# A change to a kernel

A Trainium2 kernel in raw Bass. Each change is traced through the code before it is run; then its result is given, and at the end why.

## The inputs

From the reference program:

~~~python
D_MODEL = 1024
BATCH = 1
SEQ = 512
DEPTH = 1
D_CONV = D_MODEL
CONV_A_WIDTH = 31
D_RNN = 1536
N_RNN_HEADS = 16
RNN_HEAD_DIM = D_RNN // N_RNN_HEADS
CONV_B_WIDTH = 4
LRU_C = 8.0
D_FF = 4 * D_MODEL
EPS = 1e-6
SPLITS = (D_CONV, D_CONV, D_RNN, D_RNN, D_MODEL, D_MODEL)
D_IN = sum(SPLITS)
DEPTH_2 = 2
N_A_LAYERS = DEPTH_2 // 2
N_B_LAYERS = DEPTH_2 - N_A_LAYERS
HGRN_EXPAND = 128
HGRN_HEADS = D_MODEL // HGRN_EXPAND
HGRN_DK = HGRN_EXPAND
HGRN_DV = D_MODEL // HGRN_HEADS
HGRN_CHUNK = 64
MLA_HEADS = 16
MLA_NOPE = 128
MLA_ROPE = 64
MLA_V = 128
MLA_Q_LORA = 256
MLA_KV_LORA = 256
ROPE_THETA = 10000.0
QBLOCK = 128
D_FF_2 = 4 * D_MODEL
_drawn_inputs = setup_inputs
def setup_inputs(seed=0):
    out = dict(first_inputs(seed))
    for name, value in second_inputs(seed + 1).items():
        if name != "x":
            out[name + "_2"] = value
    return out
def setup_inputs(seed=0):
    import zlib
    import numpy as np
    out = dict(_drawn_inputs(seed))
    spreads = {}
    factors = {'g_mix': 4.281,
     'conv_a_b': 2.858,
     'ln_g': 5.279,
     'ln_b': 6.024,
     'b_rg_a': 8.0,
     'b_rg_x': 8.0,
     'g_mlp': 2.754,
     'hgrn_norm_2': 3.411,
     'hgrn_g_norm_2': 4.615,
     'mla_norm_2': 8.0,
     'mla_q_norm_2': 8.0,
     'kv_in_norm_2': 8.0,
     'kv_norm_2': 8.0,
     'final_norm_2': 8.806,
     'mlp_norm_2': 3.877}
    for name, (base, spread) in spreads.items():
        noise = np.random.default_rng([zlib.crc32(name.encode()), seed]).standard_normal(out[name].shape)
        drawn = base * np.exp(spread * noise) if base else spread * noise
        out[name] = __import__('jax').numpy.asarray(drawn.astype(out[name].dtype))
    for name, factor in factors.items():
        out[name] = (out[name] * factor).astype(out[name].dtype)
    return out
~~~

## The kernel

This version passes the check below. Parts that the changes do not touch are left out, as marked.

~~~python
from contextlib import ExitStack
import numpy as np
import concourse.bass as bass
from concourse import mybir
P = 128
T = 512
TB = T // P
D = 1024
KD = D // P
D_RNN = 1536
RT = D_RNN // P
TAPS_A = 31
# ... lines 13 to 15 left out
NOPE, ROPE = 128, 64
# ... lines 17 to 19 left out
SCALE = float(NOPE + ROPE) ** -0.5
# ... lines 21 to 58 left out
FIRST = {}
_at = 0
for _name, _n in CHUNKS:
    FIRST[_name] = _at
# ... lines 63 to 68 left out
def build_program(nc, a, out):
    ctx = ExitStack()
    with ctx:
        top = [nc.sbuf_base + (-nc.sbuf_base) % 32]
        def place(name, shape, dt, at=None):
            size = int(np.prod(shape[1:])) * (1 if dt == U8 else 4)
            where = top[0] if at is None else at
            if at is None:
                top[0] += size + (-size) % 32
            return nc.alloc_sbuf_tensor_at(name, list(shape), dt, offset=where), where
        def sem(name):
            return ctx.enter_context(nc.semaphore(name))
        raw, _ = place("raw", [P, 2, 2048], F32)
        w_hi, _ = place("w_hi", [P, 2, 2048], F32R)
        w_lo, _ = place("w_lo", [P, 2, 2048], F32R)
        vec, _ = place("vec", [P, N_COLUMNS], F32)
        ident, _ = place("ident", [P, P], F32)
        ones, _ = place("ones", [P, P], F32)
        small, _ = place("small", [P, 128], F32)
        tmp, a_tmp = place("tmp", [P, 4, T], F32)
        rst, a_rst = place("rst", [P, 2, T], F32)
        X, _ = place("X", [P, KD, T], F32)
        XH, a_xh = place("XH", [P, KD, T], F32R)
        XL, _ = place("XL", [P, KD, T], F32R)
        S = top[0]
        TILE = T * 4
        x_tm, _ = place("x_tm", [P, TB, D], F32, S)
        CO, _ = place("CO", [P, KD, T], F32, S)
        MH, _ = place("MH", [P, KD, T], F32R, S)
        V, _ = place("V", [P, RT, T], F32, S + 8 * TILE)
        VGH, _ = place("VGH", [P, RT, T], F32R, S + 8 * TILE)
        G, _ = place("G", [P, RT, T], F32, S + 20 * TILE)
        VGL, _ = place("VGL", [P, RT, T], F32R, S + 20 * TILE)
        XBR_MORE = RT * 4 * 4
        XBR, _ = place("XBR", [P, RT, 4 + T], F32, S + 20 * TILE)
        SBG, _ = place("SBG", [P, KD, T], F32, S + 32 * TILE + XBR_MORE)
        ML, _ = place("ML", [P, KD, T], F32R, S + 32 * TILE + XBR_MORE)
        XHU, _ = place("XHU", [P, KD, T], F32R, S + 8 * TILE)
        XLU, _ = place("XLU", [P, KD, T], F32R, S + 32 * TILE + XBR_MORE)
        GA, _ = place("GA", [P, KD, T], F32, S + 40 * TILE + XBR_MORE)
        M, _ = place("M", [P, KD, T], F32, S + 40 * TILE + XBR_MORE)
        PAD = TAPS_A - 1
        UP, _ = place("UP", [P, 2, PAD + T], F32, a_tmp)
        VH, _ = place("VH", [P, 3, T], F32R, S + 32 * TILE + XBR_MORE)
        VL, _ = place("VL", [P, 3, T], F32R, S + 35 * TILE + XBR_MORE)
# ... lines 114 to 117 left out
        at_end = S + 48 * TILE + XBR_MORE
        FH, _ = place("FH", [P, KD, T], F32R, S)
        FL, _ = place("FL", [P, KD, T], F32R, S + KD * TILE)
        base = S
        OH, _ = place("OH", [P, KD, T], F32R, base)
        OL, _ = place("OL", [P, KD, T], F32R, base + 8 * TILE)
# ... lines 124 to 133 left out
        at_h, made = base + 16 * TILE, []
# ... lines 135 to 139 left out
        AH, _ = place("AH", [P, HEADS_M, T], F32R, a_xh)
        AL, _ = place("AL", [P, HEADS_M, T], F32R, S)
        base = S + 16 * TILE
        KN, _ = place("KN", [P, 4, T], F32, base)
        QN, _ = place("QN", [P, 4, T], F32, base + 4 * TILE)
        VT, _ = place("VT", [P, TB, 512], F32, base + 8 * TILE)
# ... lines 146 to 154 stand in the diff
        neg_t, _ = place("neg_t", [P, P], F32, base + 27 * TILE + 512)
        CKH, _ = place("CKH", [P, 2, T], F32R, base + 28 * TILE)
        CKL, _ = place("CKL", [P, 2, T], F32R, base + 30 * TILE)
        CQH, _ = place("CQH", [P, 2, T], F32R, a_tmp)
        CQL, _ = place("CQL", [P, 2, T], F32R, a_tmp + 2 * TILE)
        CQ, _ = place("CQ", [P, 8, T], F32, S + 8 * TILE)
        CK, _ = place("CK", [P, 8, T], F32, S)
        XH2, _ = place("XH2", [P, KD, T], F32R, base)
        XL2, _ = place("XL2", [P, KD, T], F32R, base + 8 * TILE)
        y_tm, _ = place("y_tm", [P, TB, D], F32, S)
        assert max(at_end, at_h, base + 32 * TILE) <= nc.sbuf_usable_end, (
            max(at_end, at_h, base + 32 * TILE) - nc.sbuf_usable_end)
        ps = ctx.enter_context(nc.psum_tensor("ps", [P, 8, T], F32))
# ... lines 168 to 171 left out
        parts_in = sem("parts_in")
        consts_in = sem("consts_in")
        x_in = [sem(f"x_in_{n}") for n in range(4)]
        ident_in = sem("ident_in")
        out_done = sem("out_done")
        S_ = {}
        def s_(name):
            if name not in S_:
                S_[name] = sem(name)
            return S_[name]
        taken_over = {
# ... lines 183 to 190 stand in the diff
            return s_(taken_over[name][0]), value + taken_over[name][1]
        kinds = {
            "norm": ["n_mix"],
            "scaled": ["n_mlp0", "n_hg", "n_mlp1", "n_mla", "n_kv", "n_mlp2"],
            "small": ["cq", "ckv"],
            "mlp": ["mlp0", "mlp1", "mlp2"],
            "sum": ["wo", "hwo", "mwo"],
        }
        kind_of = {n: kind for kind, stages in kinds.items() for n in stages}
        def signals(n, what):
            if kind_of[n] == "norm":
                return {"sq": TB, "mean": 1, "ln": 1, "inv": 1}.get(what, KD)
            if kind_of[n] == "scaled":
                if what in ("hi", "lo"):
                    return KD
                return 0 if n in ("n_hg", "n_mla") else {"sq": KD, "add": KD - 1, "mean": 1, "ln": 1, "inv": 1}[what]
# ... lines 207 to 218 left out
        def dcol(name, k):
            return vec[:, bass.ds(k + COLUMN[name], 1)]
# ... lines 221 to 230 left out
        class Count:
            def __init__(self, eng, name):
                self.eng, self.sem, self.at = eng, s_(name), 0
            def put(self, instruction):
                instruction.then_inc(self.sem, 1)
                self.at = self.at + 1
                return self.at
            def wait(self, value=None):
                self.eng.wait_ge(self.sem, self.at if value is None else value)
        def inverse_act(act, n, width, dst=None):
            act.activation(rst[:, 0], ps[:, 7], ACT.Ln, bias=col("eps"), scale=1.0 / width).then_inc(sig(n, "ln"), 1)
# ... lines 242 to 244 left out
        def norm_dve(dve, n, gain, between):
            for k in range(KD + 1):
# ... lines 247 to 253 left out
                if k >= 1:
                    dve.wait_ge(*at(n, "hi", k))
                    dve.tensor_tensor(XL[:, k - 1], tmp[:, 2 + (k - 1) % 2], XH[:, k - 1].bitcast(F32),
                                      ALU.subtract).then_inc(sig(n, "lo"), 1)
        def scaled_act(act, n, k, ready, gain, off=0, xh=XH):
            act.wait_ge(*ready)
            act.activation(xh[:, k], X[:, k], ACT.Copy, scale=col(gain, off + k)).then_inc(sig(n, "hi"), 1)
        def square_act(act, n, k):
            if k >= 4:
                act.wait_ge(*at(n, "add", k - 4 + (k == 4)))
# ... lines 264 to 268 left out
        def scaled_dve(dve, n, k, gain, off=0, xh=XH, xl=XL):
            dve.wait_ge(*at(n, "hi", k + 1))
            dve.scalar_tensor_tensor(xl[:, k], X[:, k], col(gain, off + k), xh[:, k].bitcast(F32), ALU.mult,
                                     ALU.subtract).then_inc(sig(n, "lo"), 1)
        def square_dve(dve, n, k):
# ... lines 274 to 276 left out
            if k >= 2:
                dve.wait_ge(*at(n, "add", k - 1))
            dve.tensor_tensor(rst[:, 0], rst[:, 0] if k >= 2 else tmp[:, 0], tmp[:, k % 4], ALU.add)\
                .then_inc(sig(n, "add"), 1)
        def squares_pe(pe, n):
            pe.wait_ge(*at(n, "add", KD - 1))
            pe.matmul(ps[:, 7], ones[:], rst[:, 0], start=True, stop=True).then_inc(sig(n, "mean"), 1)
        block = ctx.enter_context(nc.Block())
        @block.sync
        def _(sp):
            sp.dma_start(ident[:], a["ident"]).then_inc(ident_in, 16)
            sp.dma_start(vec[:], a["vectors"]).then_inc(consts_in, 16)
            def load_x(h):
                cols = slice(h * 256, h * 256 + 256)
                sp.dma_start(x_tm[:, :, cols], a["x"][:, :, cols].rearrange("b (t p) d -> p (b t) d", p=P)).then_inc(x_in[h], 16)
            def slot_free(c):
                sp.wait_ge(lo_done, c + 1)
# ... lines 294 to 301 left out
            def load1(c, s, w, col0, kt):
                slot_free(c)
                v = raw[:, s, 0:kt * P].rearrange("p (k n) -> p k n", k=kt)
                for h in range(2):
                    sp.dma_start(v[:, h * kt // 2:(h + 1) * kt // 2],
                                 w[h * kt * P // 2:(h + 1) * kt * P // 2, bass.ds(col0, P)]
                                 .rearrange("(k p) n -> p k n", p=P)).then_inc(raw_in[s], 16)
# ... lines 309 to 315 left out
            sp.dma_start(ones[:], a["ones"]).then_inc(consts_in, 16)
# ... lines 317 to 326 left out
            with sp.Fori(0, 4) as i:
                for s in range(2):
                    load1(2 * i + c + s, s, a["w_b_out"], i * 256 + P * s, RT)
            sp.wait_ge(s_("lru_done"), 3 + RT)
            sp.dma_start(X[:], x_keep).then_inc(s_("x_back"), 16)
            c = FIRST["ya"]
            with sp.Fori(0, 2) as i:
                for s in range(2):
                    load8(2 * i + c + s, s, a["w_a_out"], i * 512 + 256 * s)
            c = FIRST["wo"]
            with sp.Fori(0, 2) as i:
                for s in range(2):
                    load8(2 * i + c + s, s, a["w_o"], i * 512 + 256 * s)
            def load_mlp(c, up, down):
                with sp.Fori(0, 4) as q:
                    with sp.Fori(0, 2) as i:
                        for s in range(2):
                            load8(8 * q + 2 * i + c + s, s, up, q * Q_FF + i * 512 + 256 * s)
                    with sp.Fori(0, 2) as i:
                        for s in range(2):
                            load8(8 * q + 2 * i + c + 4 + s, s, down, i * 512 + 256 * s, q * Q_FF)
            load_mlp(FIRST["mlp0"], a["w_1"], a["w_2"])
            c = FIRST["hg"]
            with sp.Fori(0, HEADS_H) as h:
                for s, ws in enumerate((("hgrn_w_q_2", "hgrn_w_f_2"), ("hgrn_w_g_2", "hgrn_w_i_2"))):
                    slot_free(2 * h + c + s)
                    sp.sem_inc(s_("slot_seen"), 1)
                    v = raw[:, s].rearrange("p (k n) -> p k n", k=8)
                    for n, w in enumerate(ws):
                        sp.dma_start(v[:, :, n * P:(n + 1) * P],
                                     a[w][:, bass.ds(h * P, P)].rearrange("(k p) n -> p k n", p=P)).then_inc(raw_in[s], 16)
            c = FIRST["hwo"]
            with sp.Fori(0, 2) as i:
                for s in range(2):
                    load8(2 * i + c + s, s, a["hgrn_w_o_2"], i * 512 + 256 * s)
            load_mlp(FIRST["mlp1"], a["mlp_w_up_2"][0], a["mlp_w_down_2"][0])
            c = FIRST["kvq"]
            load8(c, 0, a["mla_w_dq_2"], 0)
            load1(c + 1, 1, a["kv_w_dkv_2"], 0, 8)
            load1(c + 2, 0, a["kv_w_dkv_2"], P, 8)
            slot_free(c + 3)
            v = raw[:, 1, 0:8 * P].rearrange("p (k n) -> p k n", k=8)
            for h in range(2):
                sp.dma_start(v[:, :, h * ROPE:(h + 1) * ROPE],
# ... lines 371 to 396 stand in the diff
            for half in range(2):
                for b, (ready, n) in enumerate((("y_act", 1), ("y_dve", 1), ("y_act", 2), ("y_dve", 2))):
                    sp.wait_ge(s_(ready), 2 * half + n)
                    cols = slice(512 * half, 512 * half + 512)
                    sp.dma_start(out[0, b * P:(b + 1) * P, cols], y_tm[:, b, cols]).then_inc(out_done, 16)
            sp.wait_ge(out_done, 16 * 2 * TB)
        @block.gpsimd
        def _(pool):
            pool.sem_inc(lo_done, 2)
            def split_lo(c, s):
                pool.wait_ge(hi_done, c + 1)
                pool.tensor_tensor(w_lo[:, s], raw[:, s], w_hi[:, s].bitcast(F32), ALU.subtract)\
                    .then_inc(lo_done, 1)
            with pool.Fori(0, N_CHUNKS // 2) as i:
# ... lines 411 to 413 left out
        def _(act):
            def split_hi(c, s):
                act.wait_ge(raw_in[s], 16 * (c - s) + 32)
                act.wait_ge(halves, 2 * c + 2)
                act.activation(w_hi[:, s], raw[:, s], ACT.Copy).then_inc(hi_done, 1)
            split_hi(0, 0)
            act.wait_ge(consts_in, 32)
            act.sem_inc(s_("z_evac"), 4)
            for k in range(KD):
                act.wait_ge(s_("x_turned"), k + 1)
                act.activation(XHU[:, k], ps[:, X_BANKS[k]], ACT.Copy, scale=col("g_mix", k)).then_inc(s_("xu_hi"), 1)
# ... lines 425 to 433 left out
            act.activation(small[:, 100:104], small[:, 96:100], ACT.Ln, bias=col("eps"), scale=1.0 / D)\
                .then_inc(sig(n, "ln"), 1)
            act.wait_ge(*at(n, "ln", 1))
            act.activation(small[:, 104:108], small[:, 100:104], ACT.Exp, scale=-0.5).then_inc(sig(n, "inv"), 1)
            act.wait_ge(s_("lam_abs"), 2)
            act.activation(small[:, 24:36], small[:, 12:24], ACT.Exp, scale=-1.0).then_inc(s_("lam_e"), 1)
# ... lines 440 to 448 left out
            def scaled_hi(ks):
                for k in ks:
                    act.wait_ge(*at("n_mix", "t", k + 1))
                    act.activation(XH[:, k], tmp[:, 2 + k % 2], ACT.Copy).then_inc(sig("n_mix", "hi"), 1)
# ... lines 453 to 463 left out
            def z_act(c, kind, i):
                dst, off, func, bias = KINDS[kind]
                if (kind, i) == ("gb", 0):
                    act.wait_ge(s_("v_done"), RT)
                if kind == "sa":
                    act.wait_ge(s_("u_done"), 2 * i + 2)
# ... lines 470 to 498 left out
            def roots_act(i):
                for j in range(3):
                    act.activation(LR_S[j], LR_S[j], ACT.Sqrt, scale=-1.0).then_inc(s_("lru_s"), 1)
# ... lines 502 to 514 left out
            act.activation(rst[:, 1], ps[:, 7], ACT.Copy, scale=1.0 / D).then_inc(s_("mu_done"), 1)
# ... lines 516 to 524 left out
            act.activation(rst[:, 0], ps[:, 7], ACT.Ln, bias=col("eps"), scale=1.0 / D).then_inc(s_("ln_inv"), 1)
            act.wait_ge(s_("ln_inv"), 1)
            act.activation(rst[:, 1], rst[:, 0], ACT.Exp, scale=-0.5).then_inc(s_("ln_inv"), 1)
# ... lines 528 to 531 left out
            for k in range(KD):
                act.wait_ge(s_("ln_u"), k + 1)
                act.activation(XH[:, k], CO[:, k], ACT.Copy).then_inc(s_("uh_done"), 1)
# ... lines 535 to 537 left out
            for j in range(4):
                split_hi(c + j + 2, j % 2)
                for t in (2 * j, 2 * j + 1):
                    act.wait_ge(s_("m_done"), t + 1)
                    act.activation(MH[:, t], M[:, t], ACT.Copy).then_inc(s_("mh_done"), 1)
# ... lines 543 to 583 left out
            def after_mlp0(k):
                act.wait_ge(*at("mlp0", "dn", 28 + k + 1))
                act.activation(XH[:, k], X[:, k], ACT.Copy, scale=small[:, 48 + k:49 + k]).then_inc(sig("n_hg", "hi"), 1)
# ... lines 587 to 589 left out
                act.activation(tmp[:, 2 + k % 2], X[:, k], ACT.Square, scale=col("g_final", k)).then_inc(s_("f_sq"), 1)
# ... lines 591 to 594 left out
            for n in range(2):
# ... lines 596 to 601 left out
                act.activation(FR[:] if n == 0 else rst[:, 1], rst[:, n], ACT.Exp, scale=-0.5).then_inc(s_("f_r"), 1)
            c = FIRST["hg"]
            def gates_act(h, first=False):
# ... lines 605 to 607 left out
                act.activation(HF[:], HF[:], ACT.Identity, scale=small[:, bass.ds(h + 112, 1)],
                               bias=small[:, bass.ds(h + 88, 1)]).then_inc(s_("hf_f"), 1)
# ... lines 610 to 613 left out
                act.activation(HK[:], HF[:], ACT.Identity, scale=-1.0, bias=ones[:, 0:1]).then_inc(s_("hk_done"), 1)
# ... lines 615 to 635 left out
            def root_out(h):
                act.wait_ge(s_("h_mean"), h + 1)
                act.activation(rst[:, 0], ps[:, 7], ACT.Ln, bias=col("eps"), scale=1.0 / P).then_inc(s_("h_ms"), 1)
                act.wait_ge(s_("h_ms"), h + 2)
                act.activation(rst[:, 1], rst[:, 0], ACT.Exp, scale=-0.5).then_inc(s_("h_inv"), 1)
            def out_act(h):
                act.wait_ge(s_("h_t2"), h + 1)
                act.activation(OH[:, bass.ds(h, 1)], tmp[:, 1:2], ACT.Copy).then_inc(s_("oh_done"), 1)
            def head_act(h, n, more=True, first=False):
# ... lines 645 to 652 left out
                act.activation(HV[:, n].rearrange("p b v -> p (b v)"), ps[:, 5], ACT.Copy).then_inc(s_("h_v"), 1)
                act.wait_ge(s_("h_kt"), h + 1)
                act.activation(HKT[:].rearrange("p b d -> p (b d)"), ps[:, 7, 0:384], ACT.Copy).then_inc(s_("h_kt_c"), 1)
# ... lines 656 to 666 left out
            act.sem_inc(s_("h_ms"), 1)
# ... lines 668 to 678 left out
            act.dma_start(cos_t[:], a["cos"]).then_inc(consts_in, 16)
            act.dma_start(sin_t[:], a["sin"]).then_inc(consts_in, 16)
            act.dma_start(swap_t[:], a["swap"]).then_inc(consts_in, 16)
# ... lines 682 to 686 left out
            c = FIRST["kvq"]
# ... lines 688 to 697 left out
            def small_rest(n, W, hi):
                act.wait_ge(*at(n, "mean", 1))
                inverse_act(act, n, LORA, W[:, 6])
                if n == "ckv":
                    split_hi(c + 5, 1)
                for k in range(2):
                    act.wait_ge(*at(n, "t", k + 1))
                    act.activation(hi[:, k], W[:, 2 + k], ACT.Copy).then_inc(sig(n, "hi"), 1)
            small_squares("cq", CQ)
            split_hi(c + 3, 1)
            small_rest("cq", CQ, CQH)
            split_hi(c + 4, 0)
            act.sem_inc(att("a_exp", 0)[0], 4)
            act.sem_inc(att("a_ptc", 0)[0], 2)
            small_squares("ckv", CK)
            small_rest("ckv", CK, CKH)
            c = FIRST["att"]
            def queries_act(i, heads):
                for h in heads:
                    act.wait_ge(*att("qn_mm", 4 * i + h + 1))
                    act.activation(QN[:, h], ps[:, h], ACT.Copy, scale=SCALE).then_inc(att("qn_done", 0)[0], 1)
            def values_out(i, blocks):
                for b in blocks:
                    if b < TB - 1:
                        act.wait_ge(*att("vt_mm", 3 * i + b + 1))
                    else:
                        act.wait_ge(halves, half_at(2 * i + c + 1, 1))
                    act.activation(VT[:, b], ps[:, 4 + b], ACT.Copy).then_inc(att("vt_done", 0)[0], 1)
# ... lines 726 to 732 stand in the diff
                split_hi(2 * i + c + 2, 0)
                values_out(i, range(2))
                def exps(h, blocks):
                    for b in blocks:
                        act.wait_ge(*att("a_max", 16 * i + 4 * h + b + 1))
# ... lines 738 to 741 left out
                def turned(h, blocks):
                    for b in blocks:
                        act.wait_ge(*att("a_pt", 16 * i + 4 * h + b + 9))
                        act.wait_ge(*att("a_pv", 4 * i + h + 1))
                        act.activation(PT[:, rows(b)], ps[:, 4 + b % 2, 0:(b + 1) * P], ACT.Copy).then_inc(att("a_ptc", 0)[0], 1)
                def out_hi(h):
                    act.wait_ge(*att("a_pv", 4 * i + h + 2))
                    act.activation(AH[:, bass.ds(4 * i + h, 1)], ps[:, 6:7], ACT.Copy).then_inc(att("ah_done", 0)[0], 1)
# ... lines 750 to 769 left out
            with act.Fori(0, 3) as i:
                head_group(i)
            head_group(3, more=False)
            sum_act("mwo", 8, "n_mlp2", "mlp_norm_2", 8, XH2)
            def after_mlp2(k):
# ... lines 775 to 778 left out
                act.activation(X[:, k], X[:, k], ACT.Copy, scale=col("final_norm_2", k)).then_inc(s_("y_gain"), 1)
# ... lines 780 to 785 left out
            act.activation(small[:, 100:104], small[:, 96:100], ACT.Exp, scale=-0.5).then_inc(s_("y_inv"), 1)
# ... lines 787 to 792 left out
        def _(dve):
# ... lines 794 to 802 left out
            def low_half(k):
                dve.wait_ge(s_("xu_hi"), k + 1)
                dve.scalar_tensor_tensor(XLU[:, k], ps[:, X_BANKS[k]], col("g_mix", k), XHU[:, k].bitcast(F32), ALU.mult,
                                         ALU.subtract).then_inc(s_("xu_lo"), 1)
# ... lines 807 to 842 left out
            dve.scalar_tensor_tensor(ch, rr, -8.0, nl, ALU.mult, ALU.add).then_inc(s_("ch_done"), 1)
# ... lines 844 to 846 left out
            dve.tensor_copy(rst[:, 1], ps[:, 7]).then_inc(s_("r_row"), 1)
            dve.wait_ge(s_("r_row"), 1)
            SCALED = [CO[:, 0], CO[:, 1], GA[:, 0], GA[:, 1]] + [XBR[:, j, 4:4 + T] for j in range(4)]
            def columns_scaled(ns):
                for n in ns:
                    dve.wait_ge(halves, half_at(n // 2, n % 2))
                    dve.tensor_tensor(SCALED[n], ps[:, n % 4], rst[:, 1], ALU.mult).then_inc(s_("z_scaled"), 1)
# ... lines 854 to 861 left out
            def gated(i):
                for n in range(2):
                    t = 2 * i + n
                    dve.wait_ge(ev, evacuated("g", t))
                    dve.tensor_tensor(UP[:, n, PAD:PAD + T], CO[:, t], GA[:, t], ALU.mult).then_inc(s_("u_done"), 1)
            def conv_a(i, taps):
                base = i * (2 * TAPS_A + 2)
                for tap in taps:
                    for n in range(2):
# ... lines 871 to 873 left out
                        src = UP[:, n, tap:tap + T]
                        w = col("conv_a_w", t * TAPS_A + tap)
                        if tap == 0:
                            dve.wait_ge(s_("u_done"), t + 1)
                            dve.tensor_scalar(acc, src, w, col("conv_a_b", t), ALU.mult, ALU.add).then_inc(cs, 1)
                        elif tap == 1:
                            dve.tensor_scalar(acc, src, w, None, ALU.mult).then_inc(cs, 1)
                        else:
                            dve.wait_ge(cs, base + 2 * (tap - 2) + n + 1)
                            dve.scalar_tensor_tensor(dst, src, w, acc, ALU.mult, ALU.add).then_inc(cs, 1)
            def conv_a_out(i):
                base = i * (2 * TAPS_A + 2)
                for n in range(2):
                    t = 2 * i + n
                    dve.wait_ge(cs, base + 2 * (TAPS_A - 1) + n + 1)
                    dve.tensor_tensor(CO[:, t], ps[:, 4 + n], CO[:, t], ALU.add).then_inc(cs, 1)
                dve.wait_ge(cs, base + 2 * TAPS_A + 2)
            def conv_b(i):
                for k in range(TAPS_B):
                    for j in range(4):
                        t = 4 * i + j
                        src = XBR[:, t, 1 + k:1 + k + T]
# ... lines 896 to 899 left out
                        if k == 0:
# ... lines 901 to 903 left out
                            dve.tensor_scalar(acc, src, w, col("conv_b_b", t), ALU.mult, ALU.add).then_inc(part, 1)
# ... lines 905 to 1007 left out
                dve.tensor_tensor(XL[:, k], CO[:, k], XH[:, k].bitcast(F32), ALU.subtract).then_inc(s_("ul_done"), 1)
# ... lines 1009 to 1016 left out
                    dve.tensor_tensor(M[:, t], M[:, t], SBG[:, t], ALU.add).then_inc(s_("m_done"), 1)
                for t in (2 * j, 2 * j + 1):
                    dve.wait_ge(s_("mh_done"), t + 1)
                    dve.tensor_tensor(ML[:, t], M[:, t], MH[:, t].bitcast(F32), ALU.subtract).then_inc(s_("ml_done"), 1)
# ... lines 1021 to 1082 left out
            def after_mlp0(k):
                dve.wait_ge(*at("n_hg", "hi", k + 1))
                dve.scalar_tensor_tensor(XL[:, k], X[:, k], small[:, 48 + k:49 + k], XH[:, k].bitcast(F32), ALU.mult,
                                         ALU.subtract).then_inc(sig("n_hg", "lo"), 1)
# ... lines 1087 to 1106 left out
            dve.tensor_scalar(small[:, 112:120], small[:, 88:96], -1.0, 1.0, ALU.mult, ALU.add).then_inc(s_("h_ready"), 1)
# ... lines 1108 to 1112 left out
            dve.tensor_tensor(rst[:, 1], rst[:, 1], FR[:], ALU.mult).then_inc(s_("f_sums"), 1)
# ... lines 1114 to 1122 left out
            def levels_dve(h, levels):
                for l in levels:
# ... lines 1125 to 1127 left out
                    dve.sem_inc(s_("h_g_seen"), 1)
# ... lines 1129 to 1136 left out
            def states_dve(h, n):
                dve.wait_ge(s_("h_st"), h + 1)
                for b_ in range(3):
# ... lines 1140 to 1142 left out
                    else:
                        dve.wait_ge(s_("h_s"), 3 * h + b_)
                        dve.scalar_tensor_tensor(HS[:, b_], HS[:, b_ - 1], HEB[:, n, b_ * P + P - 1:b_ * P + P], st,
                                                 ALU.mult, ALU.add).then_inc(s_("h_s"), 1)
# ... lines 1147 to 1149 left out
            def scan_dve(h):
                dve.wait_ge(s_("h_ln"), h + 1)
                dve.tensor_tensor_scan(HF[:], reset[:], HF[:], 0.0, ALU.mult, ALU.add).then_inc(s_("h_scan"), 1)
# ... lines 1153 to 1158 left out
            def decays_dve(h, levels):
                for l in levels:
# ... lines 1161 to 1164 left out
                    dve.tensor_tensor(ev[:, :, 0], ref, bv[:, :, 0], ALU.subtract).then_inc(s_("h_arg"), 1)
                    dve.tensor_tensor(ev[:, :, 1], bv[:, :, 1], ref, ALU.subtract).then_inc(s_("h_arg"), 1)
# ... lines 1167 to 1184 left out
            def keep_dve(s):
                dve.wait_ge(lo_done, FIRST["hwo"] + s + 3)
# ... lines 1187 to 1189 left out
            def head_dve(h, n, more=True):
# ... lines 1191 to 1221 left out
                dve.tensor_tensor(OL[:, bass.ds(h, 1)], tmp[:, 1:2], OH[:, bass.ds(h, 1)].bitcast(F32), ALU.subtract)\
                    .then_inc(s_("ho_done"), 1)
                dve.scalar_tensor_tensor(X[:, bass.ds(h, 1)], X[:, bass.ds(h, 1)], dcol("g_final", h),
                                         FR[:].rearrange("p (a t) -> p a t", a=1), ALU.mult, ALU.mult)
            dve.sem_inc(s_("h_t1"), 1)
# ... lines 1227 to 1234 left out
            with dve.Fori(0, HEADS_H // 2 - 1) as i:
# ... lines 1236 to 1248 left out
            c = FIRST["kvq"]
            def small_copy(n, W, bank, ready):
                for k in range(2):
                    dve.wait_ge(halves, ready[k])
                    dve.tensor_tensor(W[:, k], ps[:, bank + k], rst[:, 1], ALU.mult).then_inc(sig(n, "c"), 1)
            def small_norm_dve(n, W, gain, hi, lo):
                dve.wait_ge(*at(n, "inv", 1))
                for k in range(2):
                    dve.scalar_tensor_tensor(W[:, 2 + k], W[:, k], col(gain, k), W[:, 6], ALU.mult, ALU.mult)\
                        .then_inc(sig(n, "t"), 1)
                for k in range(2):
                    dve.wait_ge(*at(n, "hi", k + 1))
                    dve.tensor_tensor(lo[:, k], W[:, 2 + k], hi[:, k].bitcast(F32), ALU.subtract).then_inc(sig(n, "lo"), 1)
            small_copy("cq", CQ, 0, [half_at(c), half_at(c)])
# ... lines 1263 to 1296 stand in the diff
                        dg = ps[:, b, b * P:(b + 1) * P]
                        dve.wait_ge(*att("a_qk", t + 1))
                        dve.tensor_tensor(dg, dg, neg_t[:], ALU.add).then_inc(att("a_mask", 0)[0], 1)
                        dve.wait_ge(*att("a_mask", t + 1))
                        dve.tensor_reduce(small[:, 100 + b:101 + b], ps[:, b, 0:(b + 1) * P], AX, ALU.max, negate=True)\
                            .then_inc(att("a_max", 0)[0], 1)
                def scale_rows(h, blocks):
                    for b in blocks:
# ... lines 1305 to 1310 left out
                def out_lo(h):
                    dve.wait_ge(*att("ah_done", 4 * i + h + 1))
                    dve.tensor_tensor(AL[:, bass.ds(4 * i + h, 1)], ps[:, 6:7], AH[:, bass.ds(4 * i + h, 1)].bitcast(F32),
                                      ALU.subtract).then_inc(att("al_done", 0)[0], 1)
# ... lines 1315 to 1327 left out
            sum_scaled("mwo", 1, att("al_done", 1 + HEADS_M), "n_mlp2", "mlp_norm_2", 8, XH2, XL2)
            def after_mlp2(k):
# ... lines 1330 to 1334 left out
                dve.tensor_tensor(rst[:, 0], rst[:, 0] if k >= 2 else tmp[:, 0], tmp[:, k % 4], ALU.add)\
# ... lines 1336 to 1343 left out
        def _(pe):
            pe.sem_inc(halves, 4)
# ... lines 1346 to 1379 left out
            def turn_x(k):
                pe.wait_ge(x_in[k // 2], 16)
# ... lines 1382 to 1435 left out
            def band_pe(c, i):
                chunk_in(c)
                pe.wait_ge(s_("vl_done"), 3 * i + 3)
# ... lines 1439 to 1556 left out
            c_o = FIRST["hwo"]
# ... lines 1558 to 1704 left out
            one_tile(c + 2, 0, 5, XH2, XL2, middle=lambda: small_norm_pe("cq", CQ))
            pe.wait_ge(*at("mlp1", "dn", 36))
            one_tile(c + 3, 1, 2, XH2, XL2, middle=lambda: small_norm_pe("ckv", CK))
            c = FIRST["att"]
            pe.wait_ge(*at("cq", "lo", 2))
            pe.sem_inc(att("a_pt", 0)[0], 8)
            pe.sem_inc(att("a_pv", 0)[0], 1)
# ... lines 1712 to 1720 left out
            def head_group(i, more=True):
# ... lines 1722 to 1726 left out
                for h in range(4):
                    if h == 0:
                        pe.wait_ge(*at("ckv", "lo", 2))
                    pe.wait_ge(*att("qn_done", 4 * i + h + 1))
                    mm = product(ps[:, h], part(w_hi, 1, h * P, 2, 512, P), part(w_lo, 1, h * P, 2, 512, P),
# ... lines 1732 to 1754 stand in the diff
                        pe.wait_ge(*att("a_pm", t + 1))
                        pe.wait_ge(*att("a_ptc", t + 1))
                        if h == 0 and b < 2:
                            pe.wait_ge(*att("vt_done", 4 * i + b + 1))
                        for j in range(b + 1):
# ... lines 1760 to 1762 left out
                def weigh(h):
                    pe.wait_ge(*att("al_done", 4 * i + h + 1))
                    pe.wait_ge(*att("vt_done", 4 * i + 4))
                    for b in range(TB):
                        pe.wait_ge(*att("a_ptc", 16 * i + 4 * h + b + 3))
                        for j in range(b + 1):
                            mm = pe.matmul(ps[:, 6, b * P:(b + 1) * P], VT[:, j, h * P:(h + 1) * P],
                                           PT[:, rows(b)][:, j * P:(j + 1) * P], start=j == 0, stop=j == b)
# ... lines 1771 to 1777 stand in the diff
                    if b < TB - 1:
                        mm.then_inc(att("vt_mm", 0)[0], 1)
                    else:
                        mm.then_inc(halves, 1)
                for h in range(3):
# ... lines 1783 to 1803 left out
            def first_of_out(ks):
                chunk_in(FIRST["mwo"])
# ... lines 1806 to 1808 left out
                        pe.wait_ge(*att("a_exp", 4 + 64 - 3))
                    pe.wait_ge(*att("al_done", 2 + k))
                    mm = product(ps[:, 0], [h[k]], [l[k]], [AH[:, k]], [AL[:, k]], start=k == 0, stop=k == HEADS_M - 1)
                    if k in (7, 15):
                        mm.then_inc(halves, 1)
# ... lines 1814 to 1820 stand in the diff
            head_group(3, more=False)
            first_of_out(range(11, HEADS_M))
            single(FIRST["mwo"], 16, lambda v: at("mwo", "x", v), AH, AL, begun=1)
            mlp_pe("mlp2", XH2, XL2)
            def turn_back(n):
# ... lines 1826 to 1836 left out
            for b in range(TB):
                t = slice(b * P, (b + 1) * P)
                pe.matmul(ps[:, 7, b:b + 1], rst[:, 0, t], ones[:, 0:1], start=True, stop=False)
# ... lines 1840 to 1849 left out
def rotary():
    half = ROPE // 2
    inv_freq = np.float32(10000.0) ** (-np.arange(half, dtype=np.float32) / np.float32(half))
# ... lines 1853 to 1855 left out
    swap[np.arange(P), np.arange(P) ^ half] = 1.0
# ... lines 1857 to 1909 left out
~~~

## The check

Each version is built for the chip and then run in the instruction-level simulator with its race detector on. The run must end, and the outputs must be finite and agree with the reference within bounds. A version can fail by a data race, a semaphore race, a deadlock, NaN or inf, wrong values, a read of memory that it has not written, or a refusal by the build. The simulator fills memory that was never written with NaN and refuses most reads of bytes that still belong to an earlier tile.

## Change 1, to the kernel above

~~~diff
--- before.py
+++ after.py
@@ -146,9 +146,13 @@
         TRIANGLE = TB * (TB + 1) // 2 * P
         PM, _ = place("PM", [P, 2, TRIANGLE], F32, base + 12 * TILE)
         PT, _ = place("PT", [P, TRIANGLE], F32, base + 17 * TILE)
-        QR, _ = place("QR", [P, 4, T], F32, base + 20 * TILE)
-        KR, _ = place("KR", [P, T], F32, base + 24 * TILE)
-        KR_ODD, _ = place("KR_ODD", [P, T], F32, a_rst + TILE)
+        QS, _ = place("QS", [P, 4, T], F32R, base + 20 * TILE)
+        KRAW, _ = place("KRAW", [P, T], F32, base + 22 * TILE)
+        KRH, _ = place("KRH", [P, T], F32R, base + 24 * TILE)
+        KRL, _ = place("KRL", [P, T], F32R, a_rst + TILE)
+        QRAW, _ = place("QRAW", [P, 2, T], F32, S + 12 * TILE)
+        QSW, _ = place("QSW", [P, 2, T], F32, S + 14 * TILE)
+        QLO, _ = place("QLO", [P, 2, T], F32R, S + 14 * TILE)
         cos_t, _ = place("cos_t", [P, T], F32, base + 25 * TILE)
         sin_t, _ = place("sin_t", [P, T], F32, base + 26 * TILE)
         swap_t, _ = place("swap_t", [P, P], F32, base + 27 * TILE)
@@ -183,8 +187,8 @@
             "a_exp": ("lru_b", RT), "a_mask": ("lru_e", RT), "a_max": ("lru_iv", RT),
             "a_pm": ("lru_m1", RT), "a_pt": ("lru_r", 0), "a_ptc": ("lru_s", RT), "a_pv": ("lru_t", RT),
             "a_qk": ("lru_x", 0), "a_rs": ("vg_hi", RT), "ah_done": ("vg_t", RT), "al_done": ("vh_done", RT),
-            "kn_done": ("vl_done", RT), "qn_done": ("gb_zz", 0), "qr_a": ("gb_p", 0),
-            "qr_done": ("gb_th", 0), "qr_raw": ("gb_g", 0), "qr_swap": ("u_done", KD),
+            "kn_done": ("vl_done", RT), "qn_done": ("m_done", KD), "qr_a": ("mh_done", KD),
+            "qr_done": ("ml_done", KD), "qr_raw": ("ul_done", KD), "qr_swap": ("u_done", KD),
             "vt_done": ("x_fm", KD), "qn_mm": ("xc_sq", KD), "vt_mm": ("xc_add", KD - 1),
         }
         def att(name, value):
@@ -371,26 +375,44 @@
                              a["kv_w_dkv_2"][:, LORA:LORA + ROPE].rearrange("(k p) n -> p k n", p=P))\
                     .then_inc(raw_in[1], 16)
             c = FIRST["att"]
-            with sp.Fori(0, 4) as i:
+            src = a["mla_w_uq_2"].rearrange("(k p) (h n) -> k p h n", p=P, n=NOPE + ROPE)
+            def load_queries(i):
                 slot_free(2 * i + c)
-                src = a["mla_w_uq_2"].rearrange("(k p) (h n) -> k p h n", p=P, n=NOPE + ROPE)
                 for k in range(2):
                     sp.dma_start(raw[:, 0, k * 512:(k + 1) * 512].rearrange("p (h n) -> p h n", h=4),
-                                 src[k][:, bass.ds(i * 4, 4), 0:NOPE]).then_inc(parts_in, 16)
+                                 src[k][:, 4 * i:4 * i + 4, 0:NOPE]).then_inc(parts_in, 16)
                     sp.dma_start(raw[:, 0, 1024 + k * 256:1280 + k * 256].rearrange("p (h n) -> p h n", h=4),
-                                 src[k][:, bass.ds(i * 4, 4), NOPE:NOPE + ROPE]).then_inc(parts_in, 16)
+                                 src[k][:, 4 * i:4 * i + 4, NOPE:NOPE + ROPE]).then_inc(parts_in, 16)
                 sp.wait_ge(parts_in, i * 64 + 64)
                 sp.sem_inc(raw_in[0], 32)
+            def load_latent(i):
                 slot_free(2 * i + c + 1)
-                sp.sem_inc(s_("slot_seen"), 1)
                 for h, w in enumerate(("kv_w_uk_2", "kv_w_uv_2")):
                     sp.dma_start(raw[:, 1, h * 1024:(h + 1) * 1024].rearrange("p (k n) -> p k n", k=2),
-                                 a[w][:, bass.ds(i * 512, 512)].rearrange("(k p) n -> p k n", p=P))\
+                                 a[w][:, 512 * i:512 * i + 512].rearrange("(k p) n -> p k n", p=P))\
                         .then_inc(raw_in[1], 16)
-            c = FIRST["mwo"]
-            with sp.Fori(0, 4) as i:
-                for s in range(2):
-                    load1(2 * i + c + s, s, a["mla_w_o_2"], i * 256 + P * s, 16)
+            def cross_queries(i):
+                half = ROPE // 2
+                for p in range(2):
+                    sp.wait_ge(*att("qr_raw", 2 * i + p + 1))
+                    for r in range(0, P, half):
+                        s = r ^ half
+                        sp.dma_start(QSW[r:r + half, p], QRAW[s:s + half, p]).then_inc(x_in[p], 16)
+                for p in range(2):
+                    sp.wait_ge(*att("qr_done", 2 * i + p + 1))
+                    sp.dma_start(QS[ROPE:P, 2 * p].bitcast(F32), QLO[0:ROPE, p].bitcast(F32)).then_inc(x_in[2 + p], 16)
+                    sp.dma_start(QS[0:ROPE, 2 * p + 1].bitcast(F32), QLO[ROPE:P, p].bitcast(F32)).then_inc(x_in[2 + p], 16)
+            load_queries(0)
+            load_latent(0)
+            for i in range(3):
+                load_queries(i + 1)
+                load_latent(i + 1)
+                cross_queries(i)
+            c_o = FIRST["mwo"]
+            for n in range(8):
+                load1(n + c_o, n % 2, a["mla_w_o_2"], P * n, 16)
+                if n == 1:
+                    cross_queries(3)
             load_mlp(FIRST["mlp2"], a["mlp_w_up_2"][1], a["mlp_w_down_2"][1])
             for s in range(2):
                 load8(N_CHUNKS + s, s, a["mlp_w_down_2"][1], 512 + 256 * s, 3 * Q_FF)
@@ -726,7 +748,7 @@
             def head_group(i, more=True):
                 for h in range(2):
                     act.wait_ge(halves, half_at(2 * i + c, 1))
-                    act.activation(QR[:, 2 + h], ps[:, 4 + h], ACT.Copy, scale=SCALE).then_inc(att("qr_raw", 0)[0], 1)
+                    act.activation(QRAW[:, h], ps[:, 4 + h], ACT.Copy, scale=SCALE).then_inc(att("qr_raw", 0)[0], 1)
                 for h in range(4):
                     act.wait_ge(halves, half_at(2 * i + c + 1, 0))
                     act.activation(KN[:, h], ps[:, h], ACT.Copy).then_inc(att("kn_done", 0)[0], 1)
@@ -1263,34 +1285,41 @@
             small_norm_dve("cq", CQ, "mla_q_norm_2", CQH, CQL)
             small_copy("ckv", CK, 4, [half_at(c + 1), half_at(c + 2)])
             dve.wait_ge(halves, half_at(c + 3))
-            dve.tensor_tensor(QR[:, 2], ps[:, 2], rst[:, 1], ALU.mult).then_inc(s_("kr_raw"), 1)
+            dve.tensor_tensor(KRAW[:], ps[:, 2], rst[:, 1], ALU.mult).then_inc(s_("kr_raw"), 1)
+            small_norm_dve("ckv", CK, "kv_norm_2", CKH, CKL)
             dve.wait_ge(consts_in, 32 + 32 + 64)
             dve.wait_ge(s_("kr_raw"), 1)
             kc = chain
-            kc.put(dve.tensor_tensor(KR[:], QR[:, 2], cos_t[:], ALU.mult))
-            small_norm_dve("ckv", CK, "kv_norm_2", CKH, CKL)
+            kc.put(dve.tensor_tensor(CK[:, 5], KRAW[:], cos_t[:], ALU.mult))
             dve.wait_ge(s_("kr_swap"), 1)
             kc.put(dve.tensor_tensor(CK[:, 7], ps[:, 6], sin_t[:], ALU.mult))
             kc.wait()
-            kc.put(dve.tensor_tensor(KR[:], KR[:], CK[:, 7], ALU.add))
+            kc.put(dve.tensor_tensor(CK[:, 5], CK[:, 5], CK[:, 7], ALU.add))
             kc.wait()
-            kc.put(dve.memset(KR_ODD[0:ROPE], 0.0))
-            kc.put(dve.tensor_copy(KR_ODD[ROPE:P], KR[ROPE:P]))
+            kc.put(dve.tensor_copy(KRH[:], CK[:, 5]))
             kc.wait()
-            kc.put(dve.memset(KR[ROPE:P], 0.0))
+            kc.put(dve.tensor_tensor(KRL[:], CK[:, 5], KRH[:].bitcast(F32), ALU.subtract))
             kc.wait()
             dve.wait_ge(*at("ckv", "lo", 2))
             dve.wait_ge(*at("cq", "lo", 2))
             dve.sem_inc(att("al_done", 0)[0], 1)
             with dve.Fori(0, 4) as i:
-                for h in range(2):
-                    dve.wait_ge(*att("qr_raw", 2 * i + h + 1))
-                    dve.wait_ge(*att("qr_swap", 2 * i + h + 1))
-                    dve.tensor_tensor(rst[:, 0], ps[:, 6 + h], sin_t[:], ALU.mult).then_inc(att("qr_a", 0)[0], 1)
-                    dve.tensor_tensor(QR[:, h], QR[:, 2 + h], cos_t[:], ALU.mult).then_inc(att("qr_a", 0)[0], 1)
-                    dve.wait_ge(*att("qr_a", 4 * i + 2 * h + 2))
-                    dve.tensor_tensor(QR[:, h], QR[:, h], rst[:, 0], ALU.add).then_inc(att("qr_done", 0)[0], 1)
-                    dve.wait_ge(*att("qr_done", 2 * i + h + 1))
+                qa = att("qr_a", 0)[0]
+                for p in range(2):
+                    n = 12 * i + 6 * p
+                    dve.wait_ge(*att("qr_raw", 2 * i + p + 1))
+                    dve.tensor_tensor(rst[:, 0], QRAW[:, p], cos_t[:], ALU.mult).then_inc(qa, 1)
+                    dve.wait_ge(x_in[p], 64 * i + 80)
+                    dve.tensor_tensor(QSW[:, p], QSW[:, p], sin_t[:], ALU.mult).then_inc(qa, 1)
+                    dve.wait_ge(*att("qr_a", n + 2))
+                    dve.tensor_tensor(QRAW[:, p], rst[:, 0], QSW[:, p], ALU.add).then_inc(qa, 1)
+                    dve.wait_ge(*att("qr_a", n + 3))
+                    dve.tensor_copy(QS[:, 2 * p], QRAW[:, p]).then_inc(qa, 1)
+                    dve.wait_ge(*att("qr_a", n + 4))
+                    dve.tensor_copy(QS[ROPE:P, 2 * p + 1], QS[ROPE:P, 2 * p].bitcast(F32)).then_inc(qa, 1)
+                    dve.tensor_tensor(QLO[:, p], QRAW[:, p], QS[:, 2 * p].bitcast(F32), ALU.subtract).then_inc(qa, 1)
+                    dve.wait_ge(*att("qr_a", n + 6))
+                    dve.sem_inc(att("qr_done", 0)[0], 1)
                 def row_max(h, blocks):
                     for b in blocks:
                         t = 16 * i + 4 * h + b
@@ -1732,23 +1761,33 @@
                                  tiles(CKH, 2), tiles(CKL, 2))
                     if h == 0:
                         pe.wait_ge(*att("al_done", 4 * i + 1))
-                        for pair_ in range(2):
-                            pe.wait_ge(*att("qr_raw", 2 * i + pair_ + 1))
-                            pe.matmul(ps[:, 6 + pair_], swap_t[:], QR[:, 2 + pair_], start=True, stop=True)\
-                                .then_inc(att("qr_swap", 0)[0], 1)
+                        pe.wait_ge(*att("qr_raw", 2 * i + 2))
                 mm.then_inc(halves, 1)
                 def values(b):
                     return product_x(ps[:, 4 + b], part(w_hi, 1, 1024, 2, 512, 512), part(w_lo, 1, 1024, 2, 512, 512),
                                      [CKH[:, k, b * P:(b + 1) * P] for k in range(2)],
                                      [CKL[:, k, b * P:(b + 1) * P] for k in range(2)])
                 def scores(h, blocks=range(TB)):
-                    kr = (KR, KR_ODD)[h % 2]
-                    for b in blocks:
+                    def nope(b):
                         n = (b + 1) * P
                         pe.wait_ge(*att("a_exp", 16 * i + 4 * h + b + 1))
                         pe.matmul(ps[:, b, 0:n], QN[:, h, b * P:n], KN[:, h, 0:n], start=True, stop=False)
-                        pe.matmul(ps[:, b, 0:n], QR[:, h // 2, b * P:n], kr[:, 0:n], start=False, stop=True)\
+                    def rope(b):
+                        n = (b + 1) * P
+                        if h % 2 == 0 and b == 0:
+                            pe.wait_ge(x_in[2 + h // 2], 32 * i + 48)
+                        pe.matmul(ps[:, b, 0:n], QS[:, h, b * P:n], KRH[:, 0:n], start=False, stop=False)
+                        pe.matmul(ps[:, b, 0:n], QS[:, h, b * P:n], KRL[:, 0:n], start=False, stop=True)\
                             .then_inc(att("a_qk", 0)[0], 1)
+                    if h == 0:
+                        for b in blocks:
+                            nope(b)
+                        for b in blocks:
+                            rope(b)
+                    else:
+                        for b in blocks:
+                            nope(b)
+                            rope(b)
                 def turn(h, blocks):
                     for b in blocks:
                         t = 16 * i + 4 * h + b
@@ -1771,7 +1810,6 @@
                     mm.then_inc(att("a_pv", 0)[0], 1)
                 for b in range(TB):
                     if b == 2:
-                        pe.wait_ge(*att("qr_done", 2 * i + 2))
                         pe.wait_ge(*att("kn_done", 4 * i + 4))
                         scores(0)
                     mm = values(b)
@@ -1814,7 +1852,7 @@
             queries_pe(0, range(2))
             pe.wait_ge(consts_in, 32 + 32 + 64)
             pe.wait_ge(s_("kr_raw"), 1)
-            pe.matmul(ps[:, 6], swap_t[:], QR[:, 2], start=True, stop=True).then_inc(s_("kr_swap"), 1)
+            pe.matmul(ps[:, 6], swap_t[:], KRAW[:], start=True, stop=True).then_inc(s_("kr_swap"), 1)
             queries_pe(0, range(2, 4))
             with pe.Fori(0, 3) as i:
                 head_group(i)
~~~

### Trace

1. Hunks in order.
   - Placement: `QS` (F32R) at `base + 20 * TILE`, `KRAW` over its third tile, `KRH` at base+24, `KRL` in `rst[:, 1]`. `QRAW` goes at S+12, with `QSW` and `QLO` both at S+14.
   - `taken_over`: four semaphores move to `m_done`, `mh_done`, `ml_done` and `ul_done`, each offset KD.
   - sync: attention loads are unrolled, `cross_queries` is added on `x_in`, and `slot_seen` is dropped in the attention loads.
   - act: writes `QRAW` instead of `QR`.
   - DVE: key rope is reordered and split into high and low, and the query rope is rewritten.
   - PE: query swap matmuls are removed, the rope product becomes two F32R matmuls, and the `qr_done` wait is removed.
   - PE key swap reads `KRAW`.

2. Arithmetic. `QRAW[:, p]` holds head 2p in rows 0–63 and head 2p+1 in rows 64–127. The DMAs fill rows r..r+31 from `s = r ^ half`: 0←32, 32←0, 64←96, 96←64. That is the permutation of `swap[np.arange(P), np.arange(P) ^ half]`. `QS[:, 2p]` ends as high(2p) over low(2p), the low part from `QLO[0:ROPE]`. `QS[:, 2p+1]` ends as low(2p+1) from `QLO[ROPE:P]` over high(2p+1). The key columns are loaded twice, by `v[:, :, h * ROPE:(h + 1) * ROPE]`, so both halves of `KRH` and `KRL` hold the key. The two matmuls therefore give (qh+ql)(kh+kl). The values agree with the old product.

3. Can the low-half DMA overwrite a high half before it is copied? The DVE counts six `qa` increments per p: two products, sum, copy, half copy and low part. The waits at n+2, n+3, n+4 and n+6 match. `qr_done` is raised only after n+6, and sync waits `qr_done` at 2i+p+1 before those DMAs. For i=0 p=1, n=6 and the last wait is 12 plus KD; for i=3 p=1, n=42 and it is 48 plus KD. The `QLO` write over `QSW` follows the n+3 wait, after the sum has read `QSW`.

4. DMA counts. Each `x_in` begins at 16 from `load_x`. Four crossing DMAs give 80 at i=0, 144 at i=1 and 272 at i=3, matching `64 * i + 80`. Two low-half DMAs give 48 at i=0 and 144 at i=3, matching `32 * i + 48`. Each wait is for the whole total issued so far, so no partial completion of a later DMA can fill it, provided trip i+1 starts later; step 5 checks that. The Trainium skill's DMA page says that only the full increment of 16 per DMA shows landing, and these waits ask for it.

5. Does trip i+1 overwrite data still in use? Act writes `QRAW` again only in its next `head_group`, after its `exps` for head 3, which wait `a_max` from the DVE. The DVE's `row_max` waits `a_qk`, raised by the last rope matmul. PE waited `x_in[2]` before head 0's rope and `x_in[3]` before head 2's. So the next `qr_raw` implies that all QS reads, DVE reads and low-half DMAs of trip i are finished. The new `QSW` DMAs and QS writes wait on that `qr_raw`. The chain holds for the loop trips and for the final group.

6. Overlap with `AL` (16 tiles at S): `QRAW` is tiles 12–13 and `QSW`/`QLO` are 14–15. Groups 0 to 2 write `AL` tiles 0–11. In group 3, `out_lo` for head 0 writes tile 12 after the DVE's own rope stage; the DMA read of `QRAW` was waited through `x_in[0]`. Tiles 14 and 15 are written by heads 2 and 3, whose `ah_done` follows PE products that follow both low-half waits. `CQ` tiles 4–7 share these bytes, but PE waits `at("cq", "lo", 2)` before the queries that lead to the first `QRAW`. No conflict appears.

7. Key buffers. `KRAW` is read by the PE swap and by the DVE. The DVE waits `kr_swap`, which precedes any write to `QS[:, 2]`. `CK[:, 5]` may hold a square, whose filling lines are left out; its use now stands after `small_norm_dve("ckv", ...)`, which waits `inv`, derived from the mean. `KRL` replaces `KR_ODD` in the same bytes, after the last shown read of `rst[:, 1]` as a scale. `kc.wait()` follows each dependent write and precedes the initial `al_done` increment on which PE waits.

8. Deadlock? Sync issues both loads for group i+1 before `cross_queries(i)`. For i=0, attention chunks 2 and 3 need the split of chunks 0 and 1, done by act at `split_hi(c + 4, 0)` and in `small_rest` before any head group. For i=1, the loads need chunks 2 and 3 split during group 0, whose crossing is already issued. Chunk 3's split line is left out but must fall within that group, as its partner's does. For i=3, only output chunks 0 and 1 precede the crossing, and they need chunks 6 and 7, split in group 2. Chunk 2 of the output comes after the crossing. No cycle shows. Moving `small_norm_dve("ckv", ...)` ahead of the `kr_swap` wait leaves PE waiting only on `kr_raw`, raised earlier.

9. Removed waits. PE still waits `qr_raw` at 2i+2 before values overwrite banks 4 and 5. Old `qr_done` protected the DVE's reads of banks 6 and 7, which no longer exist, and ordered the DVE's rope writes before PE's rope products, which PE's `x_in[2 + h // 2]` wait, behind sync's `qr_done` wait, now does. The key swap's bank 6 is read before `al_done` reaches 1, and PE waits that. `slot_seen` has no printed waiter; whether a left-out line waits on it is not visible.

10. `scores(0)` opens groups in banks 0–3 with `start=True`, then adds two rope products in each. Each bank has one open group, so the PSUM rule about clearing another group's bits is respected. The four `a_exp` waits need only earlier heads, or the initial 4.

11. Semaphore reuse. `m_done` and `mh_done` are raised once per t, eight in all as the shown loops run, and `ml_done` likewise. `ul_done` is raised per k; its loop header is left out. The KD offset fits, and the dictionary shows no duplicate.

12. Legality. `QS[ROPE:P]` starts at partition 64 and both DVE inputs of each new `tensor_tensor` start at 0. DMA sides are bitcast to F32, so no cast occurs on the sync queue. The low values were already rounded to F32R when `QLO` was written. A build rule on F32R bytes arriving by DMA is possible, but the Trainium skill does not say. Space does not grow past base+32 tiles.

13. Forecast: no fault follows from the printed lines. The riskiest access is the low-half DMA into `QS`; the n+6 wait before `qr_done` and PE's `x_in[2 + h // 2]` wait close it. The remaining doubt is a build check on the DMA-written F32R operand, or a left-out waiter.

Verdict before the run: it passes the check (chance of passing: 77 in 100).

### Result

The version passed the check. It also gave the right result on a Trainium2 chip.

## Why change 1 passed

A near version failed with a data race:

~~~text
RaceCondition: Single-core race (core 0)
WRITE(QSW_111) without proper synchronization with prior op READ(CQ_121) which is DVE instruction #1357, but this WRITE is only synchronized with DVE instructions through #1354. The current op is SDMA packets on HWDGE queue of SP (qSPDynamicHW) engines 0,1,2,3,4,5,6,7,8,9,10,11,12,13,14,15 (#296 on engine 0).
Prior Instruction I-5982 : DVE TensorTensor wait:S[kr_raw]>=1 out=[dt.float32@CK_122_set+2560:[[4096, 128], [1, 512]]] in=[dt.float32@CQ_121_set+3584:[[4096, 128], [1, 512]], dt.float32@cos_t_113_set:[[512, 128], [1, 512]]] op=AluOpType.mult  update:S[chain]++1
[cut]
~~~

From that version to this one:

~~~diff
--- before.py
+++ after.py
@@ -148,4 +148,5 @@
         PT, _ = place("PT", [P, TRIANGLE], F32, base + 17 * TILE)
         QS, _ = place("QS", [P, 4, T], F32R, base + 20 * TILE)
+        KRAW, _ = place("KRAW", [P, T], F32, base + 22 * TILE)
         KRH, _ = place("KRH", [P, T], F32R, base + 24 * TILE)
         KRL, _ = place("KRL", [P, T], F32R, a_rst + TILE)
@@ -1285,10 +1286,10 @@
             small_copy("ckv", CK, 4, [half_at(c + 1), half_at(c + 2)])
             dve.wait_ge(halves, half_at(c + 3))
-            dve.tensor_tensor(CQ[:, 7], ps[:, 2], rst[:, 1], ALU.mult).then_inc(s_("kr_raw"), 1)
+            dve.tensor_tensor(KRAW[:], ps[:, 2], rst[:, 1], ALU.mult).then_inc(s_("kr_raw"), 1)
             small_norm_dve("ckv", CK, "kv_norm_2", CKH, CKL)
             dve.wait_ge(consts_in, 32 + 32 + 64)
             dve.wait_ge(s_("kr_raw"), 1)
             kc = chain
-            kc.put(dve.tensor_tensor(CK[:, 5], CQ[:, 7], cos_t[:], ALU.mult))
+            kc.put(dve.tensor_tensor(CK[:, 5], KRAW[:], cos_t[:], ALU.mult))
             dve.wait_ge(s_("kr_swap"), 1)
             kc.put(dve.tensor_tensor(CK[:, 7], ps[:, 6], sin_t[:], ALU.mult))
@@ -1852,5 +1853,5 @@
             pe.wait_ge(consts_in, 32 + 32 + 64)
             pe.wait_ge(s_("kr_raw"), 1)
-            pe.matmul(ps[:, 6], swap_t[:], CQ[:, 7], start=True, stop=True).then_inc(s_("kr_swap"), 1)
+            pe.matmul(ps[:, 6], swap_t[:], KRAW[:], start=True, stop=True).then_inc(s_("kr_swap"), 1)
             queries_pe(0, range(2, 4))
             with pe.Fori(0, 3) as i:
~~~

The riskiest spot is where the raw key lives while the DVE forms its cosine product. In the near version it sat in `CQ[:, 7]`. `CQ` starts at `S + 8 * TILE`, so tile 7 is at S+15, the bytes of `QSW[:, 1]`, which starts at `S + 14 * TILE`. The message names that pair: a `QSW` write from the SP queue and the DVE mult with input offset 3584, which is 7 × 512.

The crossing DMA waits only for `qr_raw`. ACT raises it after the query matmuls, and nothing there follows the DVE's cosine product. The message says the write was ordered through DVE #1354, while the read is #1357. Counting back over the low-part pair, #1354 is likely the second `scalar_tensor_tensor` of `small_norm_dve("ckv", ...)`, which ACT had waited for through `"t"`.

Here `KRAW` is placed at `base + 22 * TILE`, the third tile of `QS`, and no crossing DMA writes it before the DVE is done. Its next writers are the DVE's own `dve.tensor_copy(QS[:, 2 * p], QRAW[:, p])`, which stands after the `kc.wait()` calls, and the low-half DMA, gated on `qr_done`. The PE read is closed by `dve.wait_ge(s_("kr_swap"), 1)`. The rule, an order between the DMA write and the earlier read of the same bytes, comes from the code and the message.

The trace in hindsight. The forecast was right. Step 7 decided it: it found `KRAW` sharing bytes with `QS[:, 2]` and closed the PE read by `kr_swap`. It named the DVE as a reader too, but did not say what orders that cosine read before the later writes. Step 6 rightly placed `CQ` tiles 4–7 under `QRAW` and `QSW`. Step 13 ranked the low-half DMA as riskiest; the near run shows the raw key's placement was at least as delicate.

Step 8 is false in "leaves PE waiting only on `kr_raw`": `pe.wait_ge(consts_in, 32 + 32 + 64)` also precedes the swap matmul. It is false too that the change moved `small_norm_dve("ckv", ...)` ahead of the `kr_swap` wait: it stood ahead of that wait before, and the change moves it ahead of the `consts_in` and `kr_raw` waits and the cosine product. The outcome is unchanged.

The result settles the F32R doubt of step 12 and the `slot_seen` doubt of step 9. Steps 5, 8 and 11 leaned partly on left-out lines.

To carry over. When a scratch value is placed in a tile that a newly added DMA also writes, list every engine's reads of it and check that the DMA's wait follows each one, the slower engine's read included.
